# A change to a kernel

A Trainium2 kernel in raw Bass. Each change is traced through the code before it is run; then its result is given, and at the end why.

## The inputs

From the reference program:

~~~python
D_MODEL = 1024
BATCH = 1
SEQ = 512
DEPTH = 2
DEC_BATCH = 8
DEC_SEQ = 16
PAST_LEN = 512
CHUNK = 64
WINDOW = 128
N_WIN_CHUNKS = WINDOW // CHUNK
HEAD_DIM = 64
HEADS_A = 8
KV_HEADS_A = 2
GROUP = HEADS_A // KV_HEADS_A
SWA_SCALE = HEAD_DIM ** -0.5
HEADS_B = 8
Q_LORA = 384
KV_LORA = 128
NOPE_DIM = 64
ROPE_DIM = 32
V_DIM = 64
MLA_SCALE = (NOPE_DIM + ROPE_DIM) ** -0.5
ROPE_THETA = 10000.0
Q_BLOCK = 128
IN_SPLITS = (HEADS_A * HEAD_DIM, KV_HEADS_A * HEAD_DIM, KV_HEADS_A * HEAD_DIM, Q_LORA, KV_LORA, ROPE_DIM)
IN_W = sum(IN_SPLITS)
NUM_BUCKETS = 32
MAX_DIST = 128
D_FF = 2816
CONV_W = 3
ALPHA = (2 * DEPTH) ** 0.25
BETA = (8 * DEPTH) ** -0.25
LN_EPS = 1e-5
RMS_EPS = 1e-6
kernel_name = 'hybrid_swa_mla_convglu_stream_step'
f32 = jnp.float32
_drawn_inputs = setup_inputs
def setup_inputs(seed: int = 0) -> dict:
    key = jax.random.key(seed)
    ks = iter(jax.random.split(key, 32))
    def nrm(shape, scale):
        return jax.random.normal(next(ks), shape, f32) * scale
    L = DEPTH
    return {
        'x_prompt': nrm((BATCH, SEQ, D_MODEL), 1.0),
        'x_sample': nrm((DEC_BATCH, DEC_SEQ, D_MODEL), 1.0),
        'cache_swa_k': nrm((L, DEC_BATCH, WINDOW, KV_HEADS_A, HEAD_DIM), 1.0),
        'cache_swa_v': nrm((L, DEC_BATCH, WINDOW, KV_HEADS_A, HEAD_DIM), 1.0),
        'cache_mla_ckv': nrm((L, DEC_BATCH, PAST_LEN, KV_LORA), 1.0),
        'cache_mla_krope': nrm((L, DEC_BATCH, PAST_LEN, ROPE_DIM), 1.0),
        'state_conv': nrm((L, DEC_BATCH, CONV_W - 1, D_FF), 1.0),
        'rel_bias': nrm((NUM_BUCKETS, HEADS_A), 0.5),
        'w_in': nrm((L, D_MODEL, IN_W), D_MODEL ** -0.5),
        'attn_sinks': nrm((L, HEADS_A), 1.0),
        'q_norm': 1.0 + nrm((L, Q_LORA), 0.02),
        'w_uq': nrm((L, Q_LORA, HEADS_B, NOPE_DIM + ROPE_DIM), Q_LORA ** -0.5),
        'kv_norm': 1.0 + nrm((L, KV_LORA), 0.02),
        'w_uk': nrm((L, KV_LORA, HEADS_B, NOPE_DIM), KV_LORA ** -0.5),
        'w_uv': nrm((L, KV_LORA, HEADS_B, V_DIM), KV_LORA ** -0.5),
        'w_proj_a': nrm((L, HEADS_A * HEAD_DIM, D_MODEL), (HEADS_A * HEAD_DIM) ** -0.5),
        'w_proj_b': nrm((L, HEADS_B * V_DIM, D_MODEL), (HEADS_B * V_DIM) ** -0.5),
        'w_gate': nrm((L, D_MODEL, 2 * D_MODEL), D_MODEL ** -0.5),
        'b_gate': nrm((L, 2 * D_MODEL), 0.02),
        'w_out': nrm((L, D_MODEL, D_MODEL), D_MODEL ** -0.5 * BETA),
        'ln1_g': 1.0 + nrm((L, D_MODEL), 0.02),
        'ln1_b': nrm((L, D_MODEL), 0.02),
        'w_up': nrm((L, D_MODEL, 2 * D_FF), D_MODEL ** -0.5),
        'conv_w': nrm((L, CONV_W, D_FF), CONV_W ** -0.5),
        'conv_b': nrm((L, D_FF), 0.02),
        'w_down': nrm((L, D_FF, D_MODEL), D_FF ** -0.5 * BETA),
        'ln2_g': 1.0 + nrm((L, D_MODEL), 0.02),
        'ln2_b': nrm((L, D_MODEL), 0.02),
    }
def setup_inputs(seed=0):
    import zlib
    import numpy as np
    out = dict(_drawn_inputs(seed))
    spreads = {}
    factors = {'cache_mla_ckv': 2.826,
     'cache_mla_krope': 5.388,
     'rel_bias': 3.221,
     'attn_sinks': 8.0,
     'q_norm': 8.0,
     'kv_norm': 2.977,
     'b_gate': 8.0,
     'conv_b': 8.0}
    for name, (base, spread) in spreads.items():
        noise = np.random.default_rng([zlib.crc32(name.encode()), seed]).standard_normal(out[name].shape)
        drawn = base * np.exp(spread * noise) if base else spread * noise
        out[name] = __import__('jax').numpy.asarray(drawn.astype(out[name].dtype))
    for name, factor in factors.items():
        out[name] = (out[name] * factor).astype(out[name].dtype)
    return out
~~~

## The kernel

This version passes the check below. Parts that the changes do not touch are left out, as marked.

~~~python
from contextlib import ExitStack
import numpy as np
import concourse.bass as bass
from concourse import mybir
F32 = mybir.dt.float32
F32R = mybir.dt.float32r
ALU = mybir.AluOpType
ACT = mybir.ActivationFunctionType
AX = mybir.AxisListType.X
P = 128
DEPTH, D, SEQ, NREQ, TDEC, PAST, CHUNK, WINDOW = 2, 1024, 512, 8, 16, 512, 64, 128
TS = NREQ * TDEC
T = SEQ + TS
HT = T // 2
KD = D // P
# ... lines 16 to 21 left out
F1, F2 = 12, 10
BUCKETS = 32
ALPHA = (2 * DEPTH) ** 0.25
SWA_SCALE = HD ** -0.5
MLA_SCALE = (NOPE + ROPE) ** -0.5
LN_EPS, RMS_EPS = 1e-5, 1e-6
# ... lines 28 to 31 left out
BKEYS = PAST + TDEC
REL = 2 * P + WINDOW
# ... lines 34 to 40 stand in the diff
S_GP = S_UQ + 2
S_OUT = S_GP + 2 * KD
S_UP1 = S_OUT + 4
S_DN1 = S_UP1 + F1
S_UP2 = S_DN1 + KD
S_DN2 = S_UP2 + F2
assert NS == S_DN2 + KD and NS % 2 == 0
J_CQ, J_CKV, J_KR, J_QA0, J_SCQ, J_SCKV, J_QA2, J_KA, J_VA = 0, 3, 4, 5, 7, 8, 9, 11, 12
J_NOPE, J_ROPE, J_LAT, J_TOK = 13, 17, 21, 29
# ... lines 50 to 67 stand in the diff
V_QN = V_G1 + 4 * KD
V_KVN = V_QN + KQ
NV = V_KVN + 1
UNITS = [("Ap", i, g) for i in range(NB) for g in range(GROUPS)] + [("As", r, 0) for r in range(NREQ)]
# ... lines 72 to 76 left out
NU = len(UNITS)
BS_UNIT = [u for u, x in enumerate(UNITS) if x[0] == "Bs"]
AS_LAST = max(u for u, x in enumerate(UNITS) if x[0] == "As")
def build(nc, inp, out):
    ctx = ExitStack()
    with ctx:
        def sb(name, shape, dt=F32):
            return ctx.enter_context(nc.sbuf_tensor(name, shape, dt))
        x_hi = sb("x_hi", [P, KD, T], F32R)
        x_lo = sb("x_lo", [P, KD, T], F32R)
        w_raw = sb("w_raw", [P, 2, 2048])
        w_hi = sb("w_hi", [P, 2, 2048], F32R)
        w_lo = sb("w_lo", [P, 2, 2048], F32R)
        ident = sb("ident", [P, P])
        ones = sb("ones", [P, P])
        mask_q = sb("mask_q", [P, P])
        vec = sb("vec", [P, NV])
# ... lines 94 to 108 left out
        def place(name, at, shape, dt=F32):
            size = int(np.prod(shape[1:]))
            used[0] = max(used[0], at + size)
            with ExitStack() as s:
                if at:
                    s.enter_context(nc.sbuf_tensor("below_" + name, [P, at], F32))
                return s.enter_context(nc.sbuf_tensor(name, shape, dt))
# ... lines 116 to 164 left out
        h_hi = place("h_hi", 0, [P, KD, T], F32R)
        h_lo = place("h_lo", KD * T, [P, KD, T], F32R)
        ya_hi = place("ya_hi", 16 * T, [P, 4, T], F32R)
        ya_lo = place("ya_lo", 20 * T, [P, 4, T], F32R)
        yb_hi = place("yb_hi", 24 * T, [P, 4, T], F32R)
        yb_lo = place("yb_lo", 28 * T, [P, 4, T], F32R)
        gate_a = place("gate_a", 32 * T, [P, T])
        gate_b = place("gate_b", 33 * T, [P, T])
        mix_a = place("mix_a", 34 * T, [P, T])
# ... lines 174 to 181 stand in the diff
        f_ext = place("f_ext", 12 * T, [P, EXT + 2])
# ... lines 183 to 185 left out
        hf_lo = place("hf_lo", 24 * T, [P, F1, T], F32R)
# ... lines 187 to 192 left out
        def sem(name):
            return ctx.enter_context(nc.semaphore(name))
        raw_loaded = [sem("raw_loaded0"), sem("raw_loaded1")]
        raw_free, whi_ready, wlo_ready = sem("raw_free"), sem("whi_ready"), sem("wlo_ready")
        job_done, job_taken = sem("job_done"), sem("job_taken")
# ... lines 198 to 204 stand in the diff
            sem("sq_ready"), sem("rms_std"), sem("cq_scaled"), sem("cq_hi_ready"), sem("cq_lo_ready"))
        ckv_ready, kr_ready, qr_ready = sem("ckv_ready"), sem("kr_ready"), sem("qr_ready")
        bs_loaded = sem("bs_loaded")
        scores_done, peak_ready, exp_ready, probs_ready = (
            sem("scores_done"), sem("peak_ready"), sem("exp_ready"), sem("probs_ready"))
        turned, turned_act, turned_dve, out_done, out_taken = (
# ... lines 211 to 223 stand in the diff
        dve_chain = sem("dve_chain")
# ... lines 225 to 227 left out
        def halves(ap):
            return ap.rearrange("p (a n) -> p a n", a=2)
        def pair(n, parts=slice(0, P)):
            k = 2 * (n % 4)
            return ps[parts, k:k + 2, 0:HT]
        def flat(bank, n, parts=slice(0, P)):
            return ps[parts, bank:bank + 2, :].rearrange("p a n -> p (a n)")[:, 0:n]
        def settle(eng):
            eng.sem_inc(settled, 1)
# ... lines 237 to 253 left out
        def row(t, j):
            if isinstance(j, int):
                return t[:, j, :]
            return t[:, bass.ds(j, 1), :].rearrange("p a n -> p (a n)")
        def row4(t, j):
            if isinstance(j, int):
                return t[:, j]
            return t[:, bass.ds(j, 1)].rearrange("p a r n -> p (a r) n")
# ... lines 262 to 267 stand in the diff
            sp.dma_start(mask_q[:], inp["mask_q"]).then_inc(init_loaded, 16)
            sp.dma_start(rel_sb[:], inp["rel_bias"]).then_inc(init_loaded, 16)
            sp.dma_start(hot_sb[:], inp["hot"]).then_inc(init_loaded, 16)
# ... lines 271 to 278 left out
            with sp.Fori(0, DEPTH) as layer:
# ... lines 280 to 286 stand in the diff
                def load_loop(s0, n, per):
                    settle(sp)
                    with sp.Fori(0, n) as i:
# ... lines 290 to 297 stand in the diff
                sp.dma_start(cos_t[:], inp["cos"]).then_inc(par_loaded, 16)
                sp.dma_start(sin_t[:], inp["sin"]).then_inc(par_loaded, 16)
# ... lines 300 to 347 left out
                load_loop(S_OUT, 2, 2)
                load_loop(S_UP1, F1 // 2, 2)
# ... lines 350 to 355 stand in the diff
            sp.wait_ge(y_ready, KD)
            sp.dma_start(out["y_t"], res[:]).then_inc(stored, 16)
            sp.wait_ge(stored, 16 * (DEPTH * N_STORE + 1))
# ... lines 359 to 406 stand in the diff
                    A(cq_sq[:, k, :], src, ACT.Square).then_inc(sq_ready, 1)
# ... lines 408 to 445 left out
                def turned_half(u):
                    kind, i, g = UNITS[u]
                    b = u % 2
                    act.wait_ge(turned, layer * NU + u + 1)
                    if u >= 2:
# ... lines 451 to 460 stand in the diff
                        act.wait_ge(out_taken, layer * NU + NU)
                    A(ya_hi[:, k, :], y_a[:, k, :], ACT.Copy).then_inc(ya_hi_ready, 1)
                for k in range(4):
                    job(J_UV + k)
                    A(halves(yb_hi[:, k, :]), pair(J_UV + k), ACT.Copy).then_inc(yb_hi_ready, 1)
                def mix(j, ahead):
                    act.wait_ge(job_taken, layer * NJ + J_GP + 4 * j + 1)
# ... lines 468 to 501 stand in the diff
                    a = pair(job0)
                    A(f_ext[:, 2:2 + HT], a[:, 0, :], ACT.Copy)
# ... lines 504 to 517 left out
                def feed_half(f0, nf, s0, job0, after):
# ... lines 519 to 521 left out
                    for k in range(2):
                        feed(f0 + nf - 2 + k, k, nf - 2 + k, job0 + 2 * k, job0, lambda k: high(after + k))
                def down_half(s0, after):
# ... lines 525 to 539 stand in the diff
            def link(ins):
                chained[0] += 1
                ins.then_inc(dve_chain, 1)
                dve.wait_ge(dve_chain, chained[0])
# ... lines 544 to 546 left out
            TT, TSC, STT = dve.tensor_tensor, dve.tensor_scalar, dve.scalar_tensor_tensor
            dve.sem_inc(job_taken, 1)
            dve.sem_inc(layer_done, 1)
# ... lines 550 to 557 stand in the diff
                restart()
                def job(n):
                    dve.wait_ge(job_done, layer * NJ + JC + n + 1)
# ... lines 561 to 691 left out
                    dve.tensor_copy(to, src).then_inc(out_taken, 1)
# ... lines 693 to 708 stand in the diff
                for k in range(4):
                    dve.wait_ge(yb_hi_ready, layer * 4 + k + 1)
                    TT(halves(yb_lo[:, k, :]), pair(J_UV + k), halves(yb_hi[:, k, :].bitcast(F32)), ALU.subtract
# ... lines 712 to 721 stand in the diff
                    TT(mix_a[:], mix_a[:], mix_b[:], ALU.add).then_inc(mixed, 1)
# ... lines 723 to 725 left out
                def residual(n, k, j, n_loop):
                    dve.wait_ge(job_done, layer * NJ + JC + n_loop + j + 1)
                    r = row(res, j)
                    STT(halves(r), halves(row(x_hi, j).bitcast(F32)), ALPHA, pair(n + k), ALU.mult, ALU.add
# ... lines 730 to 759 stand in the diff
                    dve.wait_ge(ext_ready, layer * NF + j + 1)
                    dve.sem_inc(job_taken, 1)
# ... lines 762 to 785 left out
                settle(dve)
                with dve.Fori(0, 2) as i:
# ... lines 788 to 818 stand in the diff
                    if n >= 4:
                        pe.wait_ge(job_taken, layer * NJ + (n - 3 + 1) + i * per)
                    else:
                        pe.wait_ge(job_taken, layer * NJ + 1)
                def dense(n, s, tile0, tiles, hi, lo, k0=0, m=P, i=0, jper=0, sper=0, last=False, first=False):
                    start_job(n, False, i, jper)
                    if first:
                        pe.wait_ge(whi_ready, layer * NS + (s + 1) + i * sper)
                        pe.wait_ge(wlo_ready, layer * NS + (s + 1) + i * sper)
                    out_ = pair(n, slice(0, m))
                    for t in range(tiles):
                        k = k0 + t
                        c = (tile0 + t) * m
                        wh, wl = w_hi[:, s % 2, c:c + m], w_lo[:, s % 2, c:c + m]
                        for x, w in ((hi, wh), (lo, wh), (hi, wl)):
                            for a in range(2):
                                ins = MM(out_[:, a, :], w, x[:, k, a * HT:(a + 1) * HT],
                                         start=t == 0 and w is wh and x is hi, stop=t == tiles - 1 and w is wl)
                    ins.then_inc(job_done, 1)
                def full(n, lhs, rhs, first=True, last=True, out_=None):
                    out_ = pair(n) if out_ is None else out_
# ... lines 840 to 851 stand in the diff
                for n, tiles in ((J_SCQ, range(KQ)), (J_SCKV, [KQ])):
# ... lines 853 to 983 left out
                pe.wait_ge(job_taken, layer * NJ + J_UV + 1)
                pe.wait_ge(kr_ready, layer + 1)
# ... lines 986 to 998 stand in the diff
                    start_job(n, False)
                    for hh in range(2):
# ... lines 1001 to 1003 left out
                        MM(to[:, 0, :], lhs, q_lat[:, h, 0:HT], start=True, stop=True)
                        MM(to[:, 1, 0:SEQ - HT], lhs, q_lat[:, h, HT:SEQ], start=True, stop=True)
# ... lines 1006 to 1044 stand in the diff
                            dense(job0 + 2 * k + 1, s0 + k, KD, KD, x_hi, x_lo, last=True, **g)
                def down_half(s0, job0, nf):
                    settle(pe)
# ... lines 1048 to 1063 stand in the diff
def slabs_of(w_in, w_uq, w_gate, w_proj_a, w_proj_b, w_out, w_up, w_down):
    ar = np.arange
# ... lines 1066 to 1075 left out
    def slab(*parts):
        x = np.concatenate(parts, 1)
        out.append(np.concatenate([x, np.zeros((P, 2048 - x.shape[1]), x.dtype)], 1))
# ... lines 1079 to 1082 left out
    slab(*[tiles_of(rope[:, 4 * k:4 * k + 4][:, :, e].reshape(QL, P), ar(P))
           for k in range(2) for e in (ar(ROPE), swap)])
# ... lines 1085 to 1092 stand in the diff
        for j in range(f0, f1):
# ... lines 1094 to 1126 left out
def kernel(x_prompt, x_sample, cache_swa_k, cache_swa_v, cache_mla_ckv, cache_mla_krope, state_conv,
# ... lines 1128 to 1132 left out
    L = range(DEPTH)
# ... lines 1134 to 1140 left out
    arrays = constants() | {
# ... lines 1142 to 1148 stand in the diff
        "uv": n(w_uv).reshape(DEPTH, P, HEADS * VD),
# ... lines 1150 to 1159 left out
    inp = {k[3:]: nc.dram_tensor(k, v.shape, mybir.dt.from_np(v.dtype), kind="ExternalInput").ap()
           for k, v in arrays.items()}
    out = {k: nc.dram_tensor("out_" + k, v, F32, kind="ExternalOutput").ap() for k, v in OUTS.items()}
# ... lines 1163 to 1178 left out
~~~

## The check

Each version is built for the chip and then run in the instruction-level simulator with its race detector on. The run must end, and the outputs must be finite and agree with the reference within bounds. A version can fail by a data race, a semaphore race, a deadlock, NaN or inf, wrong values, a read of memory that it has not written, or a refusal by the build. The simulator fills memory that was never written with NaN and refuses most reads of bytes that still belong to an earlier tile.

## Change 1, to the kernel above

~~~diff
--- before.py
+++ after.py
@@ -34,7 +34,7 @@
 PITCH = HEADS * REL
 Z_W = [2048, 2048, 1024, 2048, 2048, 2048]
 UQ_W = [1536, 1536]
-GP_W = [2048, 1024]
+GP_W = [(KD + KD // 2) * P] * 2
 SLAB_W = (Z_W + UQ_W + GP_W * KD + [2048] * 4 + [2048] * F1 + [F1 * P] * KD + [2048] * F2 + [F2 * P] * KD)
 NS = len(SLAB_W)
 S_Z, S_UQ = 0, 6
@@ -50,18 +50,19 @@
 J_UV = 33
 J_GP = J_UV + 4
 J_OUT = J_GP + 4 * KD
-J_LN1 = J_OUT + KD
-J_UP1 = J_LN1 + 2
+J_UP1 = J_OUT + KD + 3
 J_DN1 = J_UP1 + 2 * F1
 J_UP2 = J_DN1 + KD
 J_DN2 = J_UP2 + 2 * F2
-J_LN2 = J_DN2 + KD
-NJ = J_LN2 + 2
+NJ = J_DN2 + KD + 3
 JC = 3
+def before_norm(job0, k):
+    return job0 + k + (k >= 2)
+J_SHIFT, J_SUM, J_SQUARES = 2, KD + 1, KD + 2
 LAST_JOB = ([1, 3, 4, 6, 10, 12, J_NOPE + 3, J_ROPE + 3] + [J_GP + 2 * k + 1 for k in range(2 * KD)]
-            + [J_OUT + 2 * k + 1 for k in range(4)] + [J_UP1 + 2 * k + 1 for k in range(F1)]
+            + [before_norm(J_OUT, 2 * k + 1) for k in range(4)] + [J_UP1 + 2 * k + 1 for k in range(F1)]
             + [J_DN1 + k for k in range(KD)] + [J_UP2 + 2 * k + 1 for k in range(F2)]
-            + [J_DN2 + k for k in range(KD)])
+            + [before_norm(J_DN2, k) for k in range(KD)])
 V_CW, V_CB, V_BG = 0, CW * NF, (CW + 1) * NF
 V_G1 = V_BG + 2 * KD
 V_B1, V_G2, V_B2 = V_G1 + KD, V_G1 + 2 * KD, V_G1 + 3 * KD
@@ -174,8 +175,11 @@
         mix_b = place("mix_b", 35 * T, [P, T])
         x_in = place("x_in", 16 * T, [P, KD, T])
         res = place("res", 16 * T, [P, KD, T])
-        sq = place("sq", 36 * T, [P, 2, T])
-        std = place("std", 38 * T, [P, T])
+        mean = place("mean", 34 * T, [P, T])
+        sum_d = place("sum_d", 35 * T, [P, T])
+        sum_sq = place("sum_sq", 36 * T, [P, T])
+        std = place("std", 36 * T, [P, T])
+        sq = place("sq", 37 * T, [P, 2, T])
         hf_hi = place("hf_hi", 0, [P, F1, T], F32R)
         EXT = 2 + SEQ + NREQ * (TDEC + 2)
         NC_ = EXT - 2
@@ -198,7 +202,6 @@
         init_loaded, init_done = sem("init_loaded"), sem("init_done")
         table_done, table_stored, bias_loaded = sem("table_done"), sem("table_stored"), sem("bias_loaded")
         bias_tab, bias_masked = sem("bias_tab"), sem("bias_masked")
-        x_hi_ready, x_lo_ready = sem("x_hi_ready"), sem("x_lo_ready")
         par_loaded = sem("par_loaded")
         sinks_ready = sem("sinks_ready")
         sq_ready, rms_std, cq_scaled, cq_hi_ready, cq_lo_ready = (
@@ -211,13 +214,16 @@
             sem("turned"), sem("turned_act"), sem("turned_dve"), sem("out_done"), sem("out_taken"))
         yb_hi_ready, ya_hi_ready, ya_lo_ready = sem("yb_hi_ready"), sem("ya_hi_ready"), sem("ya_lo_ready")
         gates_ready, mixed, h_hi_ready, h_lo_ready = sem("gates_ready"), sem("mixed"), sem("h_hi_ready"), sem("h_lo_ready")
-        res_ready, centred, ln_sq, ln_sq_used, ln_std, ln_scaled, xn_hi, xn_lo = (
-            sem("res_ready"), sem("centred"), sem("ln_sq"), sem("ln_sq_used"), sem("ln_std"), sem("ln_scaled"),
-            sem("xn_hi"), sem("xn_lo"))
+        res_ready, first_ready, shift_ready, shifted, sq_made = (
+            sem("res_ready"), sem("first_ready"), sem("shift_ready"), sem("shifted"), sem("sq_made"))
+        added_d, added_sq, mean_ready, mean_sq, ln_std, centred, ln_scaled, xn_hi, xn_lo = (
+            sem("added_d"), sem("added_sq"), sem("mean_ready"), sem("mean_sq"), sem("ln_std"), sem("centred"),
+            sem("ln_scaled"), sem("xn_hi"), sem("xn_lo"))
         ext_ready, conv_ready, gelu_ready, fh_ready, fh_hi_ready, fh_lo_ready = (
             sem("ext_ready"), sem("conv_ready"), sem("gelu_ready"), sem("fh_ready"), sem("fh_hi_ready"),
             sem("fh_lo_ready"))
         ext_clear = sem("ext_clear")
+        var_ready = sem("var_ready")
         stored, layer_done = sem("stored"), sem("layer_done")
         settled = sem("settled")
         y_ready = sem("y_ready")
@@ -262,6 +268,8 @@
         block = ctx.enter_context(nc.Block())
         @block.sync
         def _(sp):
+            for s in range(2):
+                sp.dma_start(w_raw[:, s, 0:SLAB_W[s]], inp["slabs"][s, :, 0:SLAB_W[s]]).then_inc(raw_loaded[s], 16)
             sp.dma_start(x_in[:], inp["x_t"]).then_inc(init_loaded, 16)
             sp.dma_start(ident[:], inp["ident"]).then_inc(init_loaded, 16)
             sp.dma_start(ones[:], inp["ones"]).then_inc(init_loaded, 16)
@@ -280,7 +288,7 @@
                 def load_slab(s, slab=None, first=None):
                     sp.wait_ge(raw_free, layer * NS + (s if slab is None else slab) + 1)
                     settle(sp)
-                    w = SLAB_W[s]
+                    w = SLAB_W[s % NS]
                     sp.dma_start(w_raw[:, s % 2, 0:w],
                                  inp["slabs"][bass.ds(layer * NS + (s if slab is None else slab), 1), :, 0:w]
                                  .rearrange("a p n -> p (a n)")).then_inc(raw_loaded[s % 2], 16)
@@ -290,8 +298,6 @@
                         for k in range(per):
                             load_slab(s0 + k, s0 + k + i * per)
                 at = lambda name: inp[name][bass.ds(layer, 1)]
-                load_slab(0)
-                load_slab(1)
                 sp.wait_ge(layer_done, layer + 1)
                 settle(sp)
                 sp.dma_start(vec[:], at("vec").rearrange("a p n -> p (a n)")).then_inc(par_loaded, 16)
@@ -350,6 +356,8 @@
                 load_loop(S_DN1, KD // 2, 2)
                 load_loop(S_UP2, F2 // 2, 2)
                 load_loop(S_DN2, KD // 2, 2)
+                load_slab(NS)
+                load_slab(NS + 1)
                 sp.wait_ge(ext_ready, layer * NF + NF)
                 settle(sp)
                 sp.dma_start(out["tail"][bass.ds(layer, 1)].rearrange("a p f n -> p (a f) n"), tail[:]).then_inc(stored, 16)
@@ -359,48 +367,75 @@
         @block.gpsimd
         def _(pool):
             pool.sem_inc(raw_free, 2)
+            def low(s, slab, layer=0):
+                w = SLAB_W[s % NS]
+                pool.wait_ge(whi_ready, layer * NS + slab + 1)
+                pool.tensor_tensor(w_lo[:, s % 2, 0:w], w_raw[:, s % 2, 0:w],
+                                   w_hi[:, s % 2, 0:w].bitcast(F32), ALU.subtract).then_inc(wlo_ready, 1)
+                pool.wait_ge(wlo_ready, layer * NS + slab + 1)
+                pool.sem_inc(raw_free, 1)
+            low(0, 0)
+            low(1, 1)
             with pool.Fori(0, DEPTH) as layer:
-                def low(s, slab):
-                    w = SLAB_W[s]
-                    pool.wait_ge(whi_ready, layer * NS + slab + 1)
-                    pool.tensor_tensor(w_lo[:, s % 2, 0:w], w_raw[:, s % 2, 0:w],
-                                       w_hi[:, s % 2, 0:w].bitcast(F32), ALU.subtract).then_inc(wlo_ready, 1)
-                    pool.wait_ge(wlo_ready, layer * NS + slab + 1)
-                    pool.sem_inc(raw_free, 1)
                 def low_loop(s0, n):
                     with pool.Fori(0, n) as i:
                         for k in range(2):
-                            low(s0 + k, s0 + k + i * 2)
-                for s in range(S_GP):
-                    low(s, s)
+                            low(s0 + k, s0 + k + i * 2, layer)
+                def add_up(which, k):
+                    base = (layer * 2 + which)
+                    pool.wait_ge(shifted, base * KD + k + 1)
+                    if k >= 2:
+                        pool.wait_ge(added_d, base * (KD - 2) + k - 1)
+                    pool.tensor_tensor(sum_d[:], res[:, 0, :] if k == 1 else sum_d[:], res[:, k, :], ALU.add
+                                       ).then_inc(added_d, 1)
+                    pool.wait_ge(sq_made, base * KD + k + 1)
+                    if k >= 2:
+                        pool.wait_ge(added_sq, base * (KD - 2) + k - 1)
+                    pool.tensor_tensor(sum_sq[:], sq[:, 0, :] if k == 1 else sum_sq[:], sq[:, k % 2, :], ALU.add
+                                       ).then_inc(added_sq, 1)
+                for s in range(2, S_GP):
+                    low(s, s, layer)
                 low_loop(S_GP, KD)
-                low_loop(S_OUT, 2)
-                low_loop(S_UP1, F1 // 2)
+                for k in range(3):
+                    low(S_OUT + k, S_OUT + k, layer)
+                add_up(0, 1)
+                add_up(0, 2)
+                low(S_OUT + 3, S_OUT + 3, layer)
+                add_up(0, 3)
+                add_up(0, 4)
+                low(S_UP1, S_UP1, layer)
+                add_up(0, 5)
+                add_up(0, 6)
+                low(S_UP1 + 1, S_UP1 + 1, layer)
+                low_loop(S_UP1 + 2, F1 // 2 - 1)
                 low_loop(S_DN1, KD // 2)
                 low_loop(S_UP2, F2 // 2)
-                low_loop(S_DN2, KD // 2)
+                for k in range(3):
+                    low(S_DN2 + k, S_DN2 + k, layer)
+                for k in range(1, KD - 1):
+                    low(S_DN2 + k + 2, S_DN2 + k + 2, layer)
+                    add_up(1, k)
+                low(NS + 1, NS + 1, layer)
         @block.scalar
         def _(act):
             A = act.activation
             act.wait_ge(init_loaded, 96)
             for k in range(KD):
-                A(x_hi[:, k, :], x_in[:, k, :], ACT.Copy).then_inc(x_hi_ready, 1)
+                A(x_hi[:, k, :], x_in[:, k, :], ACT.Copy).then_inc(xn_hi, 1)
+            for s in range(2):
+                act.wait_ge(raw_loaded[s], 16)
+                A(w_hi[:, s, 0:SLAB_W[s]], w_raw[:, s, 0:SLAB_W[s]], ACT.Copy).then_inc(whi_ready, 1)
             with act.Fori(0, DEPTH) as layer:
                 def high(s, i=0, per=0, jper=0):
-                    w = SLAB_W[s]
+                    w = SLAB_W[s % NS]
                     slab = s + i * per
                     act.wait_ge(raw_loaded[s % 2], layer * (NS * 8) + 8 * (slab - s % 2) + 16)
-                    if s < 2:
-                        act.wait_ge(job_done, layer * NJ + (JC - 2))
-                    else:
-                        act.wait_ge(job_done, layer * NJ + (JC + LAST_JOB[s - 2] + 1) + i * jper)
+                    act.wait_ge(job_done, layer * NJ + (JC + LAST_JOB[s - 2] + 1) + i * jper)
                     A(w_hi[:, s % 2, 0:w], w_raw[:, s % 2, 0:w], ACT.Copy).then_inc(whi_ready, 1)
                 def job(n):
                     act.wait_ge(job_done, layer * NJ + JC + n + 1)
                 def taken(n):
                     act.wait_ge(job_taken, layer * NJ + n + 2)
-                high(0)
-                high(1)
                 for k in range(KQ + 1):
                     taken(J_CQ + k)
                     src = cqz[:, k, :] if k < KQ else ckv_t[:]
@@ -451,10 +486,11 @@
                         act.wait_ge(out_done, layer * NU + u - 1)
                     A(*turned_copy(u, 0), ACT.Copy).then_inc(turned_act, 1)
                 exps(0)
+                exps(1)
                 for u in range(NU):
-                    if u + 1 < NU:
-                        exps(u + 1)
                     turned_half(u)
+                    if u + 2 < NU:
+                        exps(u + 2)
                 act.wait_ge(out_taken, layer * NU + AS_LAST + 1)
                 for k in range(4):
                     if k == 0:
@@ -468,34 +504,50 @@
                     act.wait_ge(job_done, layer * NJ + JC + J_GP + 4 * j + 1)
                     A(halves(gate_a[:]), pair(J_GP), ACT.Sigmoid, bias=vec[:, bass.ds(V_BG + j, 1)]
                       ).then_inc(gates_ready, 1)
-                    act.wait_ge(job_done, layer * NJ + JC + J_GP + 4 * j + 2)
-                    A(halves(gate_b[:]), pair(J_GP + 1), ACT.Sigmoid, bias=vec[:, bass.ds(V_BG + KD + j, 1)]
+                    ahead(0)
+                    act.wait_ge(job_done, layer * NJ + JC + J_GP + 4 * j + 3)
+                    A(halves(gate_b[:]), pair(J_GP + 2), ACT.Sigmoid, bias=vec[:, bass.ds(V_BG + KD + j, 1)]
                       ).then_inc(gates_ready, 1)
-                    ahead(0)
+                    ahead(1)
                     act.wait_ge(mixed, layer * KD + j + 1)
                     A(row(h_hi, j), mix_a[:], ACT.Copy).then_inc(h_hi_ready, 1)
-                    ahead(1)
                 with act.Fori(0, KD - 1) as j:
                     mix(j, lambda k: high(S_GP + 2 + k, j, 2, 4))
                 mix(KD - 1, lambda k: high(S_OUT + k))
-                def norm(which, job0, v_beta):
+                def shift(which, job0):
+                    act.wait_ge(job_done, layer * NJ + JC + job0 + J_SHIFT + 1)
+                    A(halves(mean[:]), pair(job0 + J_SHIFT), ACT.Copy, scale=-1.0 / P).then_inc(shift_ready, 1)
+                def square(which, k):
+                    base = layer * 2 + which
+                    act.wait_ge(shifted, base * KD + k + 1)
+                    if k >= 2:
+                        act.wait_ge(added_sq, base * (KD - 2) + max(k - 2, 1))
+                    A(sq[:, k % 2, :], res[:, k, :], ACT.Square).then_inc(sq_made, 1)
+                def norm(which, job0, v_beta, ahead):
+                    base = layer * 2 + which
+                    act.wait_ge(shifted, base * KD + KD)
+                    act.wait_ge(job_done, layer * NJ + JC + job0 + J_SUM + 1)
+                    A(halves(mean[:]), pair(job0 + J_SUM), ACT.Copy, scale=-1.0 / D).then_inc(mean_ready, 1)
+                    act.wait_ge(mean_ready, base + 1)
+                    A(sq[:, 0, :], mean[:], ACT.Square).then_inc(mean_sq, 1)
+                    act.wait_ge(var_ready, base + 1)
+                    A(std[:], std[:], ACT.Sqrt, bias=LN_EPS).then_inc(ln_std, 1)
+                    ahead()
                     for k in range(KD):
-                        n = (layer * 2 + which) * KD + k
-                        act.wait_ge(centred, n + 1)
-                        act.wait_ge(ln_sq_used, n + 1)
-                        A(sq[:, k % 2, :], res[:, k, :], ACT.Square).then_inc(ln_sq, 1)
-                    act.wait_ge(job_done, layer * NJ + JC + job0 + 2)
-                    A(halves(std[:]), pair(job0 + 1), ACT.Sqrt, bias=LN_EPS, scale=1.0 / D).then_inc(ln_std, 1)
-                    for k in range(KD):
-                        n = (layer * 2 + which) * KD + k
-                        act.wait_ge(ln_scaled, n + 1)
+                        act.wait_ge(ln_scaled, base * KD + k + 1)
                         A(x_hi[:, k, :], res[:, k, :], ACT.Identity, bias=vec[:, v_beta + k:v_beta + k + 1]
                           ).then_inc(xn_hi, 1)
+                shift(0, J_OUT)
                 high(S_OUT + 2)
+                for k in range(3):
+                    square(0, k)
                 high(S_OUT + 3)
+                square(0, 3)
+                square(0, 4)
                 high(S_UP1)
-                high(S_UP1 + 1)
-                norm(0, J_LN1, V_B1)
+                for k in range(5, KD):
+                    square(0, k)
+                norm(0, J_OUT, V_B1, lambda: high(S_UP1 + 1))
                 def feed(j, k, jj, job0, n_first, ahead):
                     act.wait_ge(job_done, layer * NJ + JC + n_first + 2 * jj + 1)
                     act.wait_ge(conv_ready, layer * NF + j + 1)
@@ -525,15 +577,22 @@
                     with act.Fori(0, KD // 2 - 1) as i:
                         for k in range(2):
                             high(s0 + 2 + k, i, 2, 2)
-                    if after is not None:
-                        high(after)
-                        high(after + 1)
+                    high(after)
+                    high(after + 1)
                 act.wait_ge(ext_clear, layer + 1)
                 feed_half(0, F1, S_UP1, J_UP1, S_DN1)
                 down_half(S_DN1, S_UP2)
                 feed_half(F1, F2, S_UP2, J_UP2, S_DN2)
-                down_half(S_DN2, None)
-                norm(1, J_LN2, V_B2)
+                high(S_DN2 + 2)
+                shift(1, J_DN2)
+                high(S_DN2 + 3)
+                square(1, 0)
+                square(1, 1)
+                for k in range(2, KD - 1):
+                    high(S_DN2 + 2 + k)
+                    square(1, k)
+                square(1, KD - 1)
+                norm(1, J_DN2, V_B2, lambda: high(NS + 1))
         @block.vector
         def _(dve):
             chained = [0]
@@ -550,8 +609,8 @@
             dve.sem_inc(conv_ready, 1)
             dve.sem_inc(fh_ready, 1)
             for k in range(KD):
-                dve.wait_ge(x_hi_ready, k + 1)
-                TT(x_lo[:, k, :], x_in[:, k, :], x_hi[:, k, :].bitcast(F32), ALU.subtract).then_inc(x_lo_ready, 1)
+                dve.wait_ge(xn_hi, k + 1)
+                TT(x_lo[:, k, :], x_in[:, k, :], x_hi[:, k, :].bitcast(F32), ALU.subtract).then_inc(xn_lo, 1)
             dve.wait_ge(table_done, 1)
             dve.tensor_copy(tab_sb[:], ps[:, :, 0:REL]).then_inc(bias_tab, 1)
             with dve.Fori(0, DEPTH) as layer:
@@ -693,16 +752,15 @@
                 dve.wait_ge(sinks_ready, layer * 2 + 2)
                 dve.wait_ge(bias_masked, layer * 2 + 2)
                 peaks(0)
+                peaks(1)
                 normalise(0)
                 for u in range(NU):
-                    if u + 1 < NU:
-                        peaks(u + 1)
                     turned_half(u)
                     if u + 1 < NU:
                         normalise(u + 1)
-                    if u >= 1:
-                        take_out(u - 1)
-                take_out(NU - 1)
+                    if u + 2 < NU:
+                        peaks(u + 2)
+                    take_out(u)
                 for k in range(4):
                     dve.wait_ge(ya_hi_ready, layer * 4 + k + 1)
                     TT(ya_lo[:, k, :], y_a[:, k, :], ya_hi[:, k, :].bitcast(F32), ALU.subtract).then_inc(ya_lo_ready, 1)
@@ -712,10 +770,13 @@
                        ).then_inc(job_taken, 1)
                 settle(dve)
                 with dve.Fori(0, KD) as j:
+                    dve.wait_ge(gates_ready, (layer * KD + j) * 2 + 1)
+                    dve.sem_inc(job_taken, 1)
+                    dve.wait_ge(job_done, layer * NJ + JC + J_GP + 4 * j + 2)
+                    TT(halves(mix_a[:]), pair(J_GP + 1), halves(gate_a[:]), ALU.mult).then_inc(job_taken, 1)
+                    dve.wait_ge(job_taken, layer * NJ + J_GP + 4 * j + 3)
                     dve.wait_ge(gates_ready, (layer * KD + j) * 2 + 2)
-                    dve.sem_inc(job_taken, 2)
-                    dve.wait_ge(job_done, layer * NJ + JC + J_GP + 4 * j + 3)
-                    TT(halves(mix_a[:]), pair(J_GP + 2), halves(gate_a[:]), ALU.mult).then_inc(job_taken, 1)
+                    dve.sem_inc(job_taken, 1)
                     dve.wait_ge(job_done, layer * NJ + JC + J_GP + 4 * j + 4)
                     TT(halves(mix_b[:]), pair(J_GP + 3), halves(gate_b[:]), ALU.mult).then_inc(job_taken, 1)
                     dve.wait_ge(job_taken, layer * NJ + J_GP + 4 * j + 5)
@@ -730,30 +791,65 @@
                         ).then_inc(job_taken, 1)
                     dve.wait_ge(job_taken, layer * NJ + n_loop + j + 2)
                     STT(r, row(x_lo, j).bitcast(F32), ALPHA, r, ALU.mult, ALU.add).then_inc(res_ready, 1)
+                def take_shift(which, job0):
+                    base = layer * 2 + which
+                    dve.wait_ge(job_taken, layer * NJ + job0 + J_SHIFT + 1)
+                    dve.wait_ge(shift_ready, base + 1)
+                    dve.sem_inc(job_taken, 1)
+                    for k in range(2):
+                        TT(res[:, k, :], res[:, k, :], mean[:], ALU.add).then_inc(shifted, 1)
+                def last_sum(which, n, k):
+                    job(n)
+                    TT(halves(res[:, k, :]), pair(n), halves(res[:, k, :]), ALU.add).then_inc(shifted, 1)
+                    dve.wait_ge(shifted, (layer * 2 + which) * KD + k + 1)
+                    dve.sem_inc(job_taken, 1)
                 def norm(which, job0, v_gain, v_beta):
-                    job(job0)
+                    base = layer * 2 + which
+                    def centre(k):
+                        TT(res[:, k, :], res[:, k, :], mean[:], ALU.add).then_inc(centred, 1)
+                    def low(k):
+                        dve.wait_ge(xn_hi, base * KD + (KD + k + 1))
+                        STT(x_lo[:, k, :], res[:, k, :], vec[:, v_beta + k:v_beta + k + 1], x_hi[:, k, :].bitcast(F32),
+                            ALU.add, ALU.subtract).then_inc(xn_lo, 1)
+                    dve.wait_ge(mean_ready, base + 1)
+                    dve.sem_inc(job_taken, 1)
+                    dve.wait_ge(mean_sq, base + 1)
+                    job(job0 + J_SQUARES)
+                    STT(halves(std[:]), pair(job0 + J_SQUARES), 1.0 / D, halves(sq[:, 0, :]), ALU.mult, ALU.subtract
+                        ).then_inc(var_ready, 1)
+                    centre(0)
+                    centre(1)
+                    dve.wait_ge(ln_std, base + 1)
+                    dve.sem_inc(job_taken, 1)
+                    link(dve.reciprocal(std[:], std[:]))
                     for k in range(KD):
-                        STT(halves(res[:, k, :]), pair(job0), -1.0 / D, halves(res[:, k, :]), ALU.mult, ALU.add
-                            ).then_inc(centred, 1)
-                    dve.wait_ge(centred, (layer * 2 + which) * KD + KD)
-                    dve.sem_inc(job_taken, 1)
-                    dve.wait_ge(ln_std, layer * 2 + which + 1)
-                    link(dve.reciprocal(std[:], std[:]))
-                    dve.sem_inc(job_taken, 1)
-                    for k in range(KD):
+                        dve.wait_ge(centred, base * KD + k + 1)
                         STT(res[:, k, :], res[:, k, :], vec[:, v_gain + k:v_gain + k + 1], std[:], ALU.mult, ALU.mult
                             ).then_inc(ln_scaled, 1)
-                    for k in range(KD):
-                        n = (layer * 2 + which) * KD + k
-                        dve.wait_ge(xn_hi, n + 1)
-                        STT(x_lo[:, k, :], res[:, k, :], vec[:, v_beta + k:v_beta + k + 1], x_hi[:, k, :].bitcast(F32),
-                            ALU.add, ALU.subtract).then_inc(xn_lo, 1)
-                settle(dve)
-                with dve.Fori(0, 2) as i:
-                    for k in range(4):
-                        residual(J_OUT, k, i * 4 + k, J_OUT)
+                        if k + 2 < KD:
+                            centre(k + 2)
+                        if k >= 1:
+                            low(k - 1)
+                    low(KD - 1)
+                for k in range(KD):
+                    n = before_norm(J_OUT, k)
+                    if k < 2:
+                        job(n)
+                        STT(halves(res[:, k, :]), halves(x_hi[:, k, :].bitcast(F32)), ALPHA, pair(n), ALU.mult, ALU.add
+                            ).then_inc(job_taken, 1)
+                        dve.wait_ge(job_taken, layer * NJ + n + 2)
+                        ins = STT(res[:, k, :], x_lo[:, k, :].bitcast(F32), ALPHA, res[:, k, :], ALU.mult, ALU.add)
+                        if k == 0:
+                            ins.then_inc(first_ready, 1)
+                        else:
+                            link(ins)
+                            take_shift(0, J_OUT)
+                    else:
+                        link(STT(res[:, k, :], x_hi[:, k, :].bitcast(F32), ALPHA, mean[:], ALU.mult, ALU.add))
+                        link(STT(res[:, k, :], x_lo[:, k, :].bitcast(F32), ALPHA, res[:, k, :], ALU.mult, ALU.add))
+                        last_sum(0, n, k)
                 restart()
-                norm(0, J_LN1, V_G1, V_B1)
+                norm(0, J_OUT, V_G1, V_B1)
                 dve.memset(f_ext[:, 0:2], 0.0).then_inc(ext_clear, 1)
                 def feed(j, jj, job0, n_first):
                     w = lambda c: vec[:, bass.ds(V_CW + c * NF + j, 1)]
@@ -788,31 +884,40 @@
                     for k in range(4):
                         residual(J_DN1, k, i * 4 + k, J_DN1)
                 feed_half(F1, F2, J_UP2)
-                dve.wait_ge(res_ready, layer * (2 * KD) + 2 * KD)
-                settle(dve)
-                with dve.Fori(0, 2) as i:
-                    for k in range(4):
-                        j = i * 4 + k
-                        dve.wait_ge(job_done, layer * NJ + JC + J_DN2 + j + 1)
-                        TT(halves(row(res, j)), pair(J_DN2 + k), halves(row(res, j)), ALU.add).then_inc(job_taken, 1)
+                dve.wait_ge(res_ready, layer * KD + KD)
+                for k in range(KD):
+                    n = before_norm(J_DN2, k)
+                    r = res[:, k, :]
+                    if k < 2:
+                        job(n)
+                        ins = TT(halves(r), pair(n), halves(r), ALU.add)
+                        if k == 0:
+                            ins.then_inc(first_ready, 1)
+                            dve.wait_ge(first_ready, layer * 2 + 2)
+                        else:
+                            link(ins)
+                        dve.sem_inc(job_taken, 1)
+                        if k == 1:
+                            take_shift(1, J_DN2)
+                    else:
+                        link(TT(r, r, mean[:], ALU.add))
+                        last_sum(1, n, k)
                 restart()
-                norm(1, J_LN2, V_G2, V_B2)
-                dve.wait_ge(xn_lo, layer * (2 * KD) + 2 * KD)
+                norm(1, J_DN2, V_G2, V_B2)
+                dve.wait_ge(xn_lo, layer * (2 * KD) + 3 * KD)
                 dve.wait_ge(stored, layer * (16 * N_STORE) + 16 * N_STORE)
                 dve.sem_inc(layer_done, 1)
-            dve.wait_ge(xn_lo, DEPTH * 2 * KD)
+            dve.wait_ge(xn_lo, KD + DEPTH * 2 * KD)
             for k in range(KD):
                 TT(res[:, k, :], x_hi[:, k, :].bitcast(F32), x_lo[:, k, :].bitcast(F32), ALU.add).then_inc(y_ready, 1)
         @block.tensor
         def _(pe):
             MM = pe.matmul
             pe.sem_inc(job_done, JC)
-            pe.sem_inc(ln_sq_used, 2)
             pe.wait_ge(init_loaded, 96)
             for h in range(HEADS):
                 ins = MM(ps[:, h, 0:REL], rel_sb[:, h * P:(h + 1) * P], hot_sb[:], start=True, stop=True)
             ins.then_inc(table_done, 1)
-            pe.wait_ge(x_lo_ready, KD)
             pe.wait_ge(bias_tab, 1)
             with pe.Fori(0, DEPTH) as layer:
                 def start_job(n, first, i=0, per=0):
@@ -840,12 +945,28 @@
                     for a in range(2):
                         ins = MM(out_[:, a, :], lhs, rhs[:, a * HT:(a + 1) * HT], start=first, stop=last)
                     return ins
+                def four(n, s, before):
+                    for k in range(4):
+                        start_job(n + k, False)
+                    for t in range(KD):
+                        pe.wait_ge(xn_lo, before + t + 1)
+                        for j in range(4):
+                            slot = j // 2
+                            if t == 0 and j % 2 == 0:
+                                pe.wait_ge(whi_ready, layer * NS + s + slot + 1)
+                                pe.wait_ge(wlo_ready, layer * NS + s + slot + 1)
+                            out_ = pair(n + j)
+                            c = (j % 2 * KD + t) * P
+                            wh, wl = w_hi[:, slot, c:c + P], w_lo[:, slot, c:c + P]
+                            for x, w in ((x_hi, wh), (x_lo, wh), (x_hi, wl)):
+                                for a in range(2):
+                                    ins = MM(out_[:, a, :], w, x[:, t, a * HT:(a + 1) * HT],
+                                             start=t == 0 and w is wh and x is x_hi, stop=t == KD - 1 and w is wl)
+                            if t == KD - 1:
+                                ins.then_inc(job_done, 1)
                 def z(n, s, tile0, m=P, first=False, last=False):
                     dense(n, s, tile0, KD, x_hi, x_lo, m=m, first=first, last=last)
-                z(0, 0, 0, first=True)
-                z(1, 0, KD, last=True)
-                z(2, 1, 0, first=True)
-                z(3, 1, KD, last=True)
+                four(0, 0, layer * (2 * KD))
                 z(4, 2, 0, first=True, last=True)
                 z(5, 3, 0, first=True)
                 z(6, 3, KD, last=True)
@@ -986,13 +1107,12 @@
                 pe.wait_ge(qr_ready, layer * 2 + 2)
                 pe.wait_ge(par_loaded, layer * (16 * N_PAR) + 16 * N_PAR)
                 scores(0)
+                scores(1)
                 for u in range(NU):
-                    if u + 1 < NU:
-                        scores(u + 1)
                     turn(u)
-                    if u >= 1:
-                        values(u - 1)
-                values(NU - 1)
+                    if u + 2 < NU:
+                        scores(u + 2)
+                    values(u)
                 pe.wait_ge(out_taken, layer * NU + NU)
                 for k in range(4):
                     n = J_UV + k
@@ -1006,39 +1126,37 @@
                         ins = MM(to[:, 1, SEQ - HT:].rearrange("p (r n) -> p r n", r=NREQ), lhs,
                                  q_lat[:, :, SEQ + h * TDEC:SEQ + (h + 1) * TDEC], start=True, stop=True)
                     ins.then_inc(job_done, 1)
-                pe.wait_ge(ya_lo_ready, layer * 4 + 4)
-                pe.wait_ge(job_taken, layer * NJ + J_GP + 1)
                 settle(pe)
                 with pe.Fori(0, KD) as j:
                     g = dict(i=j, jper=4, sper=2)
                     dense(J_GP, S_GP, 0, KD, x_hi, x_lo, first=True, **g)
-                    dense(J_GP + 1, S_GP, KD, KD, x_hi, x_lo, last=True, **g)
-                    dense(J_GP + 2, S_GP + 1, 0, 4, ya_hi, ya_lo, first=True, **g)
-                    dense(J_GP + 3, S_GP + 1, 4, 4, yb_hi, yb_lo, last=True, **g)
+                    pe.wait_ge(ya_lo_ready, layer * 4 + 4)
+                    dense(J_GP + 1, S_GP, KD, 4, ya_hi, ya_lo, **g)
+                    dense(J_GP + 2, S_GP + 1, 0, KD, x_hi, x_lo, first=True, **g)
+                    pe.wait_ge(job_taken, layer * NJ + J_GP + 1)
+                    dense(J_GP + 3, S_GP + 1, KD, 4, yb_hi, yb_lo, **g)
                 pe.wait_ge(h_lo_ready, layer * KD + KD)
-                settle(pe)
-                with pe.Fori(0, 2) as i:
-                    for k in range(4):
-                        dense(J_OUT + k, S_OUT + k // 2, (k % 2) * KD, KD, h_hi, h_lo, first=k % 2 == 0,
-                              last=k % 2 == 1, i=i, jper=4, sper=2)
-                def norm(which, job0):
+                def sums(which, job0, k):
                     base = layer * 2 + which
-                    start_job(job0, False)
-                    pe.wait_ge(res_ready, layer * (2 * KD) + res_count[which])
-                    for k in range(KD):
-                        ins = full(job0, ones[:], res[:, k, :], k == 0, k == KD - 1)
-                    ins.then_inc(job_done, 1)
-                    start_job(job0 + 1, False)
-                    for k in range(KD):
-                        pe.wait_ge(ln_sq, base * KD + k + 1)
-                        full(job0 + 1, ones[:], sq[:, k % 2, :], k == 0, k == KD - 1).then_inc(ln_sq_used, 1)
-                    pe.wait_ge(ln_sq_used, base * KD + KD + 2)
-                    pe.sem_inc(job_done, 1)
-                res_count = {0: KD, 1: 2 * KD}
-                norm(0, J_LN1)
-                def up_half(s0, job0, nf):
+                    if k == 1:
+                        start_job(job0 + J_SHIFT, False)
+                        pe.wait_ge(first_ready, base + 1)
+                        full(job0 + J_SHIFT, ones[:], res[:, 0, :]).then_inc(job_done, 1)
+                    if k == KD - 1:
+                        for n, added, rest, made, last in (
+                                (job0 + J_SUM, added_d, sum_d[:], shifted, res[:, k, :]),
+                                (job0 + J_SQUARES, added_sq, sum_sq[:], sq_made, sq[:, k % 2, :])):
+                            start_job(n, False)
+                            pe.wait_ge(added, base * (KD - 2) + KD - 2)
+                            full(n, ones[:], rest, True, False)
+                            pe.wait_ge(made, base * KD + KD)
+                            full(n, ones[:], last, False, True).then_inc(job_done, 1)
+                for k in range(KD):
+                    dense(before_norm(J_OUT, k), S_OUT + k // 2, (k % 2) * KD, KD, h_hi, h_lo, first=k % 2 == 0)
+                    sums(0, J_OUT, k)
+                def up_half(s0, job0, n):
                     settle(pe)
-                    with pe.Fori(0, nf // 2) as i:
+                    with pe.Fori(0, n) as i:
                         for k in range(2):
                             g = dict(i=i, jper=4, sper=2)
                             dense(job0 + 2 * k, s0 + k, 0, KD, x_hi, x_lo, first=True, **g)
@@ -1048,16 +1166,15 @@
                     with pe.Fori(0, 2) as i:
                         for k in range(4):
                             dense(job0 + k, s0 + k, 0, nf, hf_hi, hf_lo, first=True, last=True, i=i, jper=4, sper=4)
-                pe.wait_ge(xn_lo, layer * (2 * KD) + KD)
-                up_half(S_UP1, J_UP1, F1)
+                four(J_UP1, S_UP1, layer * (2 * KD) + KD)
+                up_half(S_UP1 + 2, J_UP1 + 4, F1 // 2 - 1)
                 pe.wait_ge(fh_lo_ready, layer * NF + F1)
                 down_half(S_DN1, J_DN1, F1)
-                up_half(S_UP2, J_UP2, F2)
+                up_half(S_UP2, J_UP2, F2 // 2)
                 pe.wait_ge(fh_lo_ready, layer * NF + NF)
-                down_half(S_DN2, J_DN2, F2)
-                pe.wait_ge(job_taken, layer * NJ + J_LN2 + 1)
-                norm(1, J_LN2)
-                pe.wait_ge(xn_lo, layer * (2 * KD) + 2 * KD)
+                for k in range(KD):
+                    dense(before_norm(J_DN2, k), S_DN2 + k, 0, F2, hf_hi, hf_lo, first=True)
+                    sums(1, J_DN2, k)
 def tiles_of(w, cols):
     w = w[:, cols]
     return w.reshape(w.shape[0] // P, P, w.shape[1]).transpose(1, 0, 2).reshape(P, -1)
@@ -1085,8 +1202,8 @@
     pa = w_proj_a[np.concatenate(q_a)]
     for j in range(KD):
         c = j * P + ar(P)
-        slab(tiles_of(w_gate, c), tiles_of(w_gate, D + c))
-        slab(tiles_of(pa, c), tiles_of(w_proj_b, c))
+        slab(tiles_of(w_gate, c), tiles_of(pa, c))
+        slab(tiles_of(w_gate, D + c), tiles_of(w_proj_b, c))
     for j in range(0, KD, 2):
         slab(tiles_of(w_out, j * P + ar(P)), tiles_of(w_out, (j + 1) * P + ar(P)))
     for f0, f1 in ((0, F1), (F1, NF)):
@@ -1142,7 +1259,7 @@
         "x_t": x.T.reshape(KD, P, T).transpose(1, 0, 2),
         "rel_bias": np.repeat(n(rel_bias), P, 1),
         "slabs": np.concatenate([slabs_of(n(w_in)[l], n(w_uq)[l], n(w_gate)[l], n(w_proj_a)[l], n(w_proj_b)[l],
-                                          n(w_out)[l], n(w_up)[l], n(w_down)[l]) for l in L]),
+                                          n(w_out)[l], n(w_up)[l], n(w_down)[l]) for l in L] + [np.zeros((2, P, 2048), np.float32)]),
         "vec": np.stack([np.concatenate([rows_of(n(v)[l]) for v in (conv_w, conv_b, b_gate, ln1_g, ln1_b, ln2_g,
                                                                     ln2_b, q_norm, kv_norm)], 1) for l in L]),
         "ukp": ukp,
~~~

### Trace

1. Hunks in diff order.
 - Constants: GP slabs become 1536 wide. Each norm owns 11 consecutive jobs; `before_norm` skips the shift job.
 - Arena: `mean` 34T, `sum_d` 35T, `sum_sq` and `std` both 36T, `sq` 37T to 39T.
 - Semaphores: `x_hi_ready`/`x_lo_ready` folded into `xn_hi`/`xn_lo`; new `first_ready`, `shift_ready`, `shifted`, `sq_made`, `added_d`, `added_sq`, `mean_ready`, `mean_sq`, `var_ready`.
 - Sync: slabs 0 and 1 load first; each layer ends by loading NS and NS+1.
 - Pool: `low` with a layer argument, new `add_up` on `sum_d`, `sum_sq`.
 - Scalar: slabs 0 and 1 converted up front, attention order shifted, gate jobs interleaved, `shift`, `square`, `norm`.
 - Vector: same attention shift, unrolled OUT and DN2 loops, new `norm`.
 - Tensor: `four`, reordered GP, `sums`.
 - Host: slab packing, two zero slabs.

2. Job numbers. J_GP = 37, J_OUT = 69, J_UP1 = 80, J_DN1 = 104, J_UP2 = 112, J_DN2 = 132, NJ = 143. OUT uses 69, 70, shift 71, then 72 to 77, sum 78, squares 79, which is 11 jobs. NJ is odd modulo 4, but `pair(n)` uses the in-layer n, and n < 4 waits `layer * NJ + 1`, meaning every earlier job is taken. The numbering is consistent.

3. Slab counts. S_GP = 8, S_OUT = 24, S_UP1 = 28, NS even. `raw_free` starts at 2, and slab s waits s + 1, so slab s-2 has been released; s = NS obeys the same rule. Pool's last loop takes `S_DN2 + k + 2` for k = 1..6, reaching S_DN2 + 8 = NS, then NS + 1. Scalar's `high` calls give the same list. `LAST_JOB[NS - 1]` exists. Two extra host slabs cover layer 1's read past the end. No count is off.

4. GP packing. Gate 8 tiles (1024) plus projection 4 tiles (512) make 1536; `dense(J_GP + 1, S_GP, KD, 4, ...)` starts at tile 8, matching `slab(tiles_of(w_gate, c), tiles_of(pa, c))`. Does scalar's `ahead(0)` between the gates deadlock? It needs job J_GP+1 done, which PE finishes without `gate_b`. `ahead(1)` needs J_GP+3, whose bank pair was freed long before. No cycle.

5. Removed `x_lo_ready` wait. `four(0, 0, layer * (2 * KD))` waits `xn_lo` 1..8 in layer 0 and 17..24 in layer 1; the initial 8 plus 16 per layer make those the right values. Its jobs finish only after all eight, so arena writes that wait for those jobs cannot overtake `x_in` reads.

6. `mean` at 34T and `sum_d` at 35T lie inside `hf_lo` (24T to 36T). Does `shift(1, ...)` destroy data that PE still reads for DN2? DN2 reads F2 = 10 rows, ending at 34T exactly. Rows 10 and 11 belong to DN1, already consumed. In the first norm, `mix_a`'s last readers precede `h_lo_ready`, which PE waits for before any OUT job. The overlay is clean.

7. Vector's own chain: `take_shift` reads res[0] after its write carried only `first_ready`. PE waits `first_ready`, scalar waits that job, vector waits `shift_ready`; the ordering is transitive. `link` is used before `restart()`, whose body is left out; the printed lines show no miscount.

8. `added_d` by hand, base 0: Pool runs k = 1..6, six increments, matching `base * (KD - 2) + KD - 2`. Trip 1 writes sum_d = res0 + res1 after `shifted` ≥ 2. Trip 6 adds res6. PE adds res7 after `shifted` ≥ 8. The sums are right.

9. `sq` slot reuse. `square(k)` waits `added_sq` ≥ max(k-2, 1). k = 2 overwrites slot 0, read by add 1: needs 1. k = 4: add 2, needs 2. k = 6: add 4, needs 4. k = 7 overwrites slot 1, read by add 5: needs 5. All squares are guarded.

10. One more write into slot 0 exists: `A(sq[:, 0, :], mean[:], ACT.Square).then_inc(mean_sq, 1)`. Slot 0 then holds the square of res6, and its reader is Pool's `add_up(which, 6)`, with `sq[:, k % 2, :]`, k % 2 = 0. Does scalar know that add 6 has finished? Its strongest `added_sq` wait is the 5 of `square(7)`.
 Its later waits are `shifted` ≥ 8, from vector; `job_done` for J_SUM; and its own `mean_ready`.

11. Could J_SUM carry the order? PE's J_SUM waits `added_d` ≥ 6 and `shifted` ≥ 8. Pool's trip 6 issues the `sum_d` add, which posts `added_d` = 6, then waits `sq_made`, and only then issues the `sum_sq` add reading sq[0]. `added_d` therefore precedes that read. The wait on `added_sq` ≥ 6 sits in J_SQUARES, issued after J_SUM has posted `job_done`. The awaited value JC + job0 + 10 is J_SUM's own, not J_SQUARES's.

12. Could another wait close it? In the first norm `norm` directly follows `square(0, 7)`, and `high(S_UP1 + 1)` comes only in `ahead()` after `ln_std`. In the second norm `high(NS + 1)` is equally late; `high(NS)` precedes add 6, since Pool runs `low(NS)` before `add_up(1, 6)`. Nothing orders scalar's write of sq[0] after Pool's read. The Trainium overview page states that engines run in parallel and synchronize only through semaphores, so this is a write-after-read race in both norms.
 Usually the eighth OUT job gives Pool time to finish, so values may come out right; the ordering is missing all the same.

13. The rest of the norm. `std` shares 36T with `sum_sq`, but vector writes it after J_SQUARES, when PE has read it. `STT` there takes one PSUM and one SBUF input, which is legal. `four(J_UP1, ...)` needs `job_taken` through J_SQUARES, supplied before the scaling loop. No cycle appears.

14. Attention reorder: scores run two ahead; PE issues `scores(u + 2)` after `turn(u)`, and scalar and vector follow in a compatible order. The bodies are left out, so no fault is claimed.

15. Weighing: the one fault found is the unordered pair on `sq[:, 0, :]`, missing on every schedule, first met in layer 0's first norm. Numbers and progress look sound, so the race detector should report a data race.

Verdict before the run: it fails with a data race (chance of passing: 7 in 100).

### Result

The version failed with a data race.

~~~text
RaceCondition: Single-core race (core 0)
WRITE(sq) without proper synchronization with prior op READ(sq) which is Pool instruction #46, but this WRITE is only synchronized with Pool instructions through #45.
Prior Instruction I-829 :  PL TensorTensor wait:S[added_sq]>=R[Pool_tmp_823] out=[dt.float32@sum_sq_set:[[640, 128], [1, 640]]] in=[dt.float32@sum_sq_set:[[640, 128], [1, 640]], dt.float32@sq_set:[[1280, 128], [1, 640]]] op=AluOpType.add  update:S[added_sq]++1
Current Instruction I-1725 : ACT Activation wait:S[mean_ready]>=R[Activation_tmp_1722] out=[dt.float32@sq_set:[[1280, 128], [1, 640]]] in=[dt.float32@mean_set:[[640, 128], [1, 640]], 0, 1, 0] func=ActivationFunctionType.Square  update:S[mean_sq]++1
~~~

## Trying a fix

Step 10 found it: I-1725 is scalar's `mean_sq` write to `sq[:, 0, :]`; I-829, Pool instruction #46, is its unfinished reader, `add_up`'s sixth `sum_sq` add. Scalar's order reaches only #45, so `norm` must itself wait for `added_sq` at six per norm.

~~~diff
--- before.py
+++ after.py
@@ -530,4 +530,5 @@
                     A(halves(mean[:]), pair(job0 + J_SUM), ACT.Copy, scale=-1.0 / D).then_inc(mean_ready, 1)
                     act.wait_ge(mean_ready, base + 1)
+                    act.wait_ge(added_sq, base * (KD - 2) + KD - 2)
                     A(sq[:, 0, :], mean[:], ACT.Square).then_inc(mean_sq, 1)
                     act.wait_ge(var_ready, base + 1)
~~~

Six `added_sq` increments per norm make `base * (KD - 2) + KD - 2` the count of the sixth add, in both norms and layers. The add needs only `shifted`, `sq_made` and slab conversions that scalar issues before `norm`, so the wait closes no cycle. The next norm's increments come after it. The remaining risk is a second fault in the overlays of `mean` and `sum_sq` or in the left-out attention bodies, which the first race hid. Chance of passing: 82 in 100.

The patched version passed the check.

The passing run confirms that awaiting the sixth `sum_sq` add removes the reported race and that no other fault stops the check; the patched version was not run on a chip. The patch cures the fault and keeps the whole change. It gives up only the overlap of that add with Scalar's square of the mean. The forecast's "needs only" is incomplete: the add also waits for `added_d` and `added_sq` from Pool's own earlier adds. Its "must itself wait" is too strict: a PE wait for the sixth `added_sq` before J_SUM's matmuls would also order Scalar's write, through J_SUM's `job_done` (not run).

## Why change 1 failed

The deciding rule is in the Trainium skill's architecture overview: engines are ordered only by semaphores, so a slot's new writer on another engine than its last reader needs a wait, its own or through a chain, that covers that reader.

Before the change PE read the squares in `sq`. Scalar waited for `ln_sq_used` before each square, and wrote nothing else there. On a chip an early write would put the squared mean into `sum_sq` and spoil the variance (not run).

The trace in hindsight. The trace's forecast was right, with the real cause. Steps 10 and 11 decided it: the strongest `added_sq` wait is 5, and of Pool's two add counters J_SUM carries only `added_d`.

Step 11 has one false clause, which does not touch the finding: the `added_sq` wait is "issued after J_SUM has posted `job_done`". PE waits for no `job_done` there; it only issues J_SQUARES after issuing J_SUM's matmuls.

Step 14 rested on left-out bodies. The patched version keeps the new attention order, gate order and arena overlays, so the check settles those doubts from steps 4, 6 and 14, and those of the try's forecast; it says nothing about a chip. The trace named no second fault, and the run showed none. Pool instruction #46 in the message fits only layer 0's first norm.

To carry over. When a change reuses a rotating buffer slot for one extra value, check that the new writer is ordered after the completion of the slot's last reader, by its own wait or through a chain of waits. A semaphore posted by that reader's preceding instruction, here `added_d` before the sixth `added_sq`, does not cover it.
